# A change to a kernel

A Trainium2 kernel in raw Bass. Each change is traced through the code before it is run; then its result is given, and at the end why.

## The inputs

From the reference program:

~~~python
D_MODEL = 1024
BATCH = 1
SEQ = 256
DEPTH = 2
CTX_LEN = 256
GRID_W = 64
ROPE_BASE = 10000.0
NORM_EPS = 1e-6
LN_EPS = 1e-5
NEG_INF = -1e30
N_MOD = 9
FFN_RES = 0.5
D_FF = 2816
A_HEADS = 8
A_KV_HEADS = 2
A_HEAD_DIM = 64
A_WINDOW = 128
A_BLOCK = 128
B_CH = 512
B_KERNEL = 31
A_Q_W = A_HEADS * A_HEAD_DIM
A_KV_W = A_KV_HEADS * A_HEAD_DIM
AB_IN_W = A_Q_W + 2 * A_KV_W + 2 * B_CH
AB_OUT_W = A_Q_W + B_CH
C_HEADS = 8
C_Q_LORA = 256
C_KV_LORA = 256
C_NOPE = 128
C_ROPE = 64
C_V = 128
C_BLOCK = 128
kernel_name = "hybrid_prefix_dit_macaron_block"
_drawn_inputs = setup_inputs
def setup_inputs(seed: int = 0) -> dict:
    key = jax.random.key(seed)
    ks = jax.random.split(key, 32)
    f32 = jnp.float32
    n_even = (DEPTH + 1) // 2
    n_odd = DEPTH // 2
    def w(k, shape, fan_in, gain=1.0):
        return jax.random.normal(k, shape, f32) * (gain * fan_in ** -0.5)
    def ones_noise(k, shape):
        return 1.0 + 0.02 * jax.random.normal(k, shape, f32)
    def small(k, shape):
        return 0.02 * jax.random.normal(k, shape, f32)
    return {
        "x": jax.random.normal(ks[0], (BATCH, SEQ, D_MODEL), f32),
        "c": jax.random.normal(ks[1], (BATCH, D_MODEL), f32),
        "ctx": jax.random.normal(ks[2], (BATCH, CTX_LEN, D_MODEL), f32),
        "c_ctx": jax.random.normal(ks[3], (D_MODEL,), f32),
        "w_mod": w(ks[4], (DEPTH, D_MODEL, N_MOD * D_MODEL), D_MODEL, 0.5),
        "b_mod": small(ks[5], (DEPTH, N_MOD * D_MODEL)),
        "g_norm": ones_noise(ks[6], (DEPTH, 3, D_MODEL)),
        "ffn_w_in": w(ks[7], (DEPTH, 2, D_MODEL, 2 * D_FF), D_MODEL),
        "ffn_w_out": w(ks[8], (DEPTH, 2, D_FF, D_MODEL), D_FF),
        "ab_w_in": w(ks[9], (n_even, D_MODEL, AB_IN_W), D_MODEL),
        "a_sink": 0.5 * jax.random.normal(ks[10], (n_even, A_HEADS), f32),
        "b_w_dw": w(ks[11], (n_even, B_KERNEL, B_CH), B_KERNEL),
        "b_b_dw": small(ks[12], (n_even, B_CH)),
        "b_ln_g": ones_noise(ks[13], (n_even, B_CH)),
        "b_ln_b": small(ks[14], (n_even, B_CH)),
        "ab_w_out": w(ks[15], (n_even, AB_OUT_W, D_MODEL), AB_OUT_W),
        "c_w_dq": w(ks[16], (n_odd, D_MODEL, C_Q_LORA), D_MODEL),
        "c_g_q": ones_noise(ks[17], (n_odd, C_Q_LORA)),
        "c_w_uq": w(ks[18], (n_odd, C_Q_LORA, C_HEADS * (C_NOPE + C_ROPE)), C_Q_LORA),
        "c_w_dkv": w(ks[19], (n_odd, D_MODEL, C_KV_LORA + C_ROPE), D_MODEL),
        "c_g_kv": ones_noise(ks[20], (n_odd, C_KV_LORA)),
        "c_w_uk": w(ks[21], (n_odd, C_KV_LORA, C_HEADS * C_NOPE), C_KV_LORA),
        "c_w_uv": w(ks[22], (n_odd, C_KV_LORA, C_HEADS * C_V), C_KV_LORA),
        "c_w_o": w(ks[23], (n_odd, C_HEADS * C_V, D_MODEL), C_HEADS * C_V),
        "g_final": ones_noise(ks[24], (D_MODEL,)),
    }
def setup_inputs(seed=0):
    import zlib
    import numpy as np
    out = dict(_drawn_inputs(seed))
    spreads = {}
    factors = {'b_mod': 2.697,
     'g_norm': 8.0,
     'a_sink': 8.0,
     'b_b_dw': 28.725,
     'b_ln_g': 37.213,
     'b_ln_b': 41.964,
     'c_g_q': 8.0,
     'c_g_kv': 22.354,
     'g_final': 23.341}
    for name, (base, spread) in spreads.items():
        noise = np.random.default_rng([zlib.crc32(name.encode()), seed]).standard_normal(out[name].shape)
        drawn = base * np.exp(spread * noise) if base else spread * noise
        out[name] = __import__('jax').numpy.asarray(drawn.astype(out[name].dtype))
    for name, factor in factors.items():
        out[name] = (out[name] * factor).astype(out[name].dtype)
    return out
~~~

## The kernel

This version passes the check below. Parts that the changes do not touch are left out, as marked.

~~~python
from contextlib import ExitStack
import numpy as np
import concourse.bass as bass
from concourse import mybir
P = 128
D = 1024
DT = D // P
LAT, CTX = 256, 256
TOK = LAT + CTX
D_FF = 2816
GROUPS = (8, 8, 6)
SLAB = 2048
HALF = SLAB // 2
# ... lines 14 to 17 left out
NOPE, ROPE, C_V, LORA = 128, 64, 128, 256
N_MOD = 9
MODT = N_MOD * DT
# ... lines 21 to 23 left out
FFN_SLABS = sum(g + 4 for g in GROUPS)
W_FFN0 = 0
W_AB = W_FFN0 + FFN_SLABS
W_FFN1 = W_AB + 8 + 4
W_FFN2 = W_FFN1 + FFN_SLABS
# ... lines 29 to 33 left out
FFN_W = (W_FFN0, W_FFN1, W_FFN2, W_FFN3)
# ... lines 35 to 37 left out
B_AB = FFN_OUTS
B_MLA = 3 * FFN_OUTS + 4
# ... lines 40 to 46 stand in the diff
NORM_BASE, CALL = {}, {}
_n = _c = 0
# ... lines 49 to 54 left out
_n = 0
# ... lines 56 to 72 left out
def build(nc, tokens, cond, gain, cond_cols, vecs, consts, wmod, wstream, out):
    F32, F32R, I32 = mybir.dt.float32, mybir.dt.float32r, mybir.dt.int32
    ALU, ACT, AX = mybir.AluOpType, mybir.ActivationFunctionType, mybir.AxisListType
    ds = bass.ds
    with ExitStack() as ctx:
        def sb(name, shape, dt=F32, where=ctx):
            return where.enter_context(nc.sbuf_tensor(name, shape, dt))
        def sem(name):
            return ctx.enter_context(nc.semaphore(name))
        xT = sb("xT", [P, DT, TOK])
        a_hi = sb("a_hi", [P, DT, TOK], F32R)
        a_lo = sb("a_lo", [P, DT, TOK], F32R)
        h_hi = sb("h_hi", [P, 8, TOK], F32R)
        h_lo = sb("h_lo", [P, 8, TOK], F32R)
        raw = sb("raw", [P, 2, SLAB])
        w_hi = sb("w_hi", [P, 2, SLAB], F32R)
        w_lo = sb("w_lo", [P, 2, SLAB], F32R)
        with ExitStack() as wide:
            spare = sb("spare", [P, 2048], where=wide)
        latent_copies = sb("latent_copies", [P, 3, TOK])
        kr_even_hi = sb("kr_even_hi", [P, TOK], F32R)
        work = sb("work", [P, 4, TOK])
        with ExitStack() as norms:
            sq = sb("sq", [P, 2, TOK], where=norms)
            ss = sb("ss", [P, 2, TOK], where=norms)
# ... lines 98 to 127 left out
        ry = sb("ry", [P, 6])
        hv = sb("hv", [P, 6])
# ... lines 130 to 135 stand in the diff
        gate_rows = sb("gate_rows", [P, D + P])
        with ExitStack() as turned:
            ab_pt = sb("ab_pt", [P, 2, 2, TOK], where=turned)
            ab_v = sb("ab_v", [P, TOK], where=turned)
        with ExitStack() as first:
# ... lines 141 to 146 left out
            keys_lo = sb("keys_lo", [P, 2, TOK], F32R, where=first)
        q_hi = sb("q_hi", [P, 7, TOK], F32R)
        q_lo = sb("q_lo", [P, 7, TOK], F32R)
# ... lines 150 to 155 stand in the diff
        high_slabs = (w_hi[:, 0], w_hi[:, 1], h_hi[:, 4:8].rearrange("p a n -> p (a n)"))
        low_slabs = (w_lo[:, 0], w_lo[:, 1], h_lo[:, 4:8].rearrange("p a n -> p (a n)"))
# ... lines 158 to 160 left out
        sil, prod = work[:, 0:2], work[:, 2:4]
# ... lines 162 to 170 left out
        ps = [ctx.enter_context(nc.psum_tensor(f"ps{i}", [P, 512], F32)) for i in range(8)]
        OUTB = 4
# ... lines 173 to 175 left out
        AB_S_BANK, AB_O_BANK, LN_BANK = (0, 1), 2, 3
        GLU_BANKS = ((4, 5), (6, 7), (4, 5), (4, 5))
# ... lines 178 to 183 stand in the diff
        in_small = sem("in_small")
        raw_loaded = [sem(f"raw_loaded{i}") for i in range(3)]
        hi_ready = sem("hi_ready")
        lo_ready = sem("lo_ready")
        slab_done = sem("slab_done")
        mod_loaded = [sem(f"mod_loaded{i}") for i in range(4)]
        mod_first = sem("mod_first")
        mod_dots = sem("mod_dots")
# ... lines 192 to 208 left out
        pair_free = sem("pair_free")
        sil_ready = sem("sil_ready")
# ... lines 211 to 217 left out
        hhi_ready = sem("hhi_ready")
        hid_ready = sem("hid_ready")
        tile0_done = sem("tile0_done")
        out_free = [sem(f"out_free{i}") for i in range(2)]
# ... lines 222 to 262 left out
        stat_ready = sem("stat_ready")
        lat_copy = sem("lat_copy")
# ... lines 265 to 270 stand in the diff
        CONV_ADDS = THIRD_ADDS + POOL_TAPS - 1
        REST_FROM = TAPS + OWN_TAPS
# ... lines 273 to 299 left out
        LAST_TURNS = (LAST_PAIRS - 3) // 2
        LAST_STEPS = [(1 + c, 2 + 2 * c, 2 + 3 * c) for c in range(2)]
# ... lines 302 to 307 stand in the diff
            return [(slice(0, P), hi[:, i])], [(slice(0, P), hi[:, i], lo[:, i])]
        AB_LOWS = (((LOW, h_hi[LOW, 4], keys_lo[LOW, 0]), (HIGH, h_lo[HIGH, 4], keys_lo[HIGH, 1])),)
        AB_LOWS += tuple(((LOW, h_hi[LOW, t], h_hi[HIGH, t]), (HIGH, h_lo[HIGH, t], h_lo[LOW, t])) for t in range(4))
        AB_PIECES = [(0, 4, (slab_done, W_AB + 1))]
# ... lines 312 to 317 left out
        MLA_BANKS = ((6,), (0, 1), (4, 5), (0, 1), (4, 5), (2, 3), (6, 7), (4, 5), (2, 3), (0, 1), (6, 7), (2, 3))
# ... lines 319 to 328 left out
        MLA_PIECES = {}
        for i, parts in enumerate(MLA_STEPS):
            for t, (kind, n) in enumerate(parts):
                bank = ps[MLA_BANKS[i][t]]
# ... lines 333 to 335 left out
                elif kind == "q" and n >= 4:
                    even, odd = q_hi[:, n], q_lo[:, n]
# ... lines 338 to 382 left out
        block = ctx.enter_context(nc.Block())
        @block.sync
        def _(sp):
# ... lines 386 to 390 left out
            def mod_tile(n, slot, wait=None):
                if wait is not None:
                    sp.wait_ge(mod_dots, wait)
                sp.dma_start(mring[:, slot], wmod[ds(n, 1)].rearrange("a p n -> p (a n)")) \
                  .then_inc(mod_loaded[slot], 16)
# ... lines 396 to 410 left out
            def plain(w0, w2):
                for w in range(w0, w2):
                    slab(w, w % 2, w - 1)
            def both(w0, n0, turns):
                with sp.Fori(0, turns) as i:
                    for j in range(2):
                        for k in range(2):
                            n = i * 4 + (n0 + 2 * j + k)
                            mod_tile(n, 2 * j + k, n - 3)
                        w = i * 2 + (w0 + j)
                        slab(w, (w0 + j) % 2, w - 1)
            both(4, MOD_FIRST + 4, MOD_STEPS // 2 - 1)
            plain(W_FFN0 + 2 + MOD_STEPS, W_FFN1 + 4)
            n0 = MOD_FIRST + 2 * MOD_STEPS
# ... lines 425 to 442 stand in the diff
                    slab(w + j, (w1 + j) % 2, w + (j - 1))
            def last_slab(r, i=0):
                sp.dma_start(raws[last_place(r)], wstream[ds(i + (W_FFN3 + r), 1)].rearrange("a p n -> p (a n)")) \
                  .then_inc(raw_loaded[last_place(r)], 16)
            sp.wait_ge(lo_ready, W_FFN3 + 1)
            last_slab(2)
            sp.dma_start(gain_row, gain.partition_broadcast(P).rearrange("p a n -> p (a n)")).then_inc(in_gain, 16)
# ... lines 450 to 459 left out
        def _(pool):
# ... lines 461 to 467 left out
            def split_lo(w, slot):
                pool.wait_ge(hi_ready, w + 1)
                pool.tensor_tensor(w_lo[:, slot], raw[:, slot], w_hi[:, slot].bitcast(F32),
                                   ALU.subtract).then_inc(lo_ready, 1)
# ... lines 472 to 494 left out
            for i in range(len(AB_UNITS) + 6):
# ... lines 496 to 505 left out
                if i == 11:
                    slot = Q23 % 2
                    pool.wait_ge(query_hi, 1)
                    pool.tensor_tensor(w_lo[:, slot, SECOND_QUERY], raw[:, slot, SECOND_QUERY],
                                       w_hi[:, slot, SECOND_QUERY].bitcast(F32), ALU.subtract).then_inc(lo_ready, 1)
# ... lines 511 to 513 left out
                    add_taps(at, at + ADDS_AT[i])
                    at += ADDS_AT[i]
# ... lines 516 to 521 stand in the diff
            pool.memset(kr_odd_hi[LOW].bitcast(F32), 0.0).then_inc(kr_zeros, 1)
            pool.wait_ge(kr_zeros, 2)
            pool.wait_ge(lo_ready, W_MLA + 4)
# ... lines 525 to 527 left out
        def _(act):
            def split_hi(w, slot, base, i=None):
                value = 16 * (base // 2 + 1)
                act.wait_ge(raw_loaded[slot], value if i is None else i * 16 + value)
                act.activation(w_hi[:, slot], raw[:, slot], ACT.Copy).then_inc(hi_ready, 1)
# ... lines 533 to 571 left out
            def lat_tail(name, w, b):
                for j in range(4):
# ... lines 574 to 576 left out
                    for t in range(2):
                        act.wait_ge(out_free[t], b + j + 3)
                        square(name, 2 * j, xT[:, 2 * j + t, half(0)], sq[:, t, half(0)])
                if w + 5 < N_SLABS:
# ... lines 581 to 589 stand in the diff
                            act.activation(sil[:, (f + j) % 2, 0:nt], ps[2 * ((f + j) % 2)][:, 0:nt],
                                           ACT.Silu).then_inc(sil_ready, 1)
                            act.wait_ge(pair_free, i + (f + j + 3))
                            act.activation(h_hi[:, ds(i + j, 1), 0:nt].rearrange("p a n -> p (a n)"),
                                           prod[:, (f + j) % 2, 0:nt], ACT.Copy).then_inc(hhi_ready, 1)
                            act.wait_ge(raw_loaded[(w + j) % 2], i * 8 + 16 * ((w + j + 2) // 2 + 1))
                            act.activation(w_hi[:, (w + j) % 2], raw[:, (w + j) % 2],
                                           ACT.Copy).then_inc(hi_ready, 1)
                    w, f = w + size, f + size
# ... lines 599 to 611 stand in the diff
                    act.wait_ge(rope_full, TURNED.index((kind, n)) + 1)
                else:
# ... lines 614 to 898 left out
        def _(dve):
            count = [0]
            def link(ins):
                count[0] += 1
                ins.then_inc(chain, 1)
                dve.wait_ge(chain, count[0])
            def mod_dot(slot, value, n):
                dve.wait_ge(mod_loaded[slot], value)
                dve.wait_ge(mod_first, n + 1)
                dve.tensor_tensor_reduce(unread[:], mring[:, slot], cb[:, 0], 1.0, 0.0,
                                         ALU.mult, ALU.add, stage[:, 0, slot:slot + 1]).then_inc(mod_first, 1)
                dve.tensor_tensor_reduce(mring[:, slot], mring[:, slot], cb[:, 1], 1.0, 0.0, ALU.mult, ALU.add,
                                         stage[:, 1, slot:slot + 1]).then_inc(mod_dots, 1)
            def mod_store(n, done):
                dve.wait_ge(mod_dots, done)
                dve.tensor_copy(modc[:, :, ds(n, 4)], stage[:]).then_inc(mod_cols, 4)
                dve.wait_ge(mod_cols, done)
# ... lines 916 to 1054 left out
            def out_tiles(s, b, w, j, nt, i=None):
                k = (lambda x: x) if i is None else (lambda x: i + x)
                for t in range(2):
                    dve.wait_ge(*((slab_done, k(w + j + 1)) if t else (tile0_done, k(b + j + 1))))
                    bank = ps[OUTB + 2 * ((b + j) % 2) + t]
                    m = 2 * j + t if i is None else i * 2 + (2 * j + t)
                    for v in range(nt // LAT):
                        c = slice(v * LAT, (v + 1) * LAT)
                        if i is None:
                            x, g = xT[:, m, c], gate[:, s, v, m:m + 1]
                        else:
                            x, g = xT[:, ds(m, 1), c].rearrange("p a n -> p (a n)"), gate[:, s, v, ds(m, 1)]
                        last = dve.scalar_tensor_tensor(out=x, in0=bank[:, c], scalar=g, in1=x,
                                                        op0=ALU.mult, op1=ALU.add)
                    last.then_inc(out_free[t], 1)
            def split_lo(w, slot, i=None):
# ... lines 1071 to 1076 stand in the diff
                    dve.wait_ge(cond_ready, 2)
                sub = (0, 2, 3, 5)[s]
                w, f, b = FFN_W[s], s * FFN_STEPS, B_FFN[s]
# ... lines 1080 to 1104 stand in the diff
                        dve.wait_ge(mod_cols, n0)
# ... lines 1106 to 1111 stand in the diff
                            out_tiles(sub, b, w, j, nt, i)
                            split_lo(w + j + 2, (w + j) % 2, i)
                            if phase in mods:
# ... lines 1115 to 1136 left out
            def piece_low(kind, n):
                src, _, los, _ = MLA_PIECES[kind, n]
# ... lines 1139 to 1144 left out
            def dve_taps(first, last):
                for n in range(first, last):
# ... lines 1147 to 1164 left out
                    else:
                        ins = dve.scalar_tensor_tensor(out=whole if c == 1 and tap == TAPS - 1 else sums, in0=x, scalar=col,
# ... lines 1167 to 1190 left out
            def attention(units, u0, pt_hi_buf, pt_lo_buf, out_to):
                for i in range(len(units) + 6):
# ... lines 1193 to 1214 left out
                    if 5 <= i < 9:
# ... lines 1216 to 1219 left out
                        ins = dve.tensor_tensor(w_lo[:, rest % 2, part], raw[:, rest % 2, part],
# ... lines 1221 to 1473 left out
        def _(pe):
# ... lines 1475 to 1478 left out
            def weights(slot, c0, n=P):
                return w_hi[:, slot, c0:c0 + n], w_lo[:, slot, c0:c0 + n]
# ... lines 1481 to 1549 left out
                def product(t, k):
                    return passes(ps[OUTB + 2 * ((b + j) % 2) + t][:, 0:nt], *weights(slot, (t * kt + k) * P),
                                  *operand(k, slice(0, nt)), k == 0, k == kt - 1)
# ... lines 1553 to 1567 left out
            def both_tail(name, b, w, kt, operand, inputs):
# ... lines 1569 to 1589 left out
                def product(v, j, t):
                    c = half(v)
                    if v:
                        pe.wait_ge(lat_added, 4 * SPLIT.index(name) + 2 * (j - 2) + t + 1)
                    for k in range(kt):
                        last = passes(ps[OUTB + 2 * (j % 2) + t][:, c], *weights((w + j) % 2, (t * kt + k) * P),
                                      *operand(k, c), k == 0, k == kt - 1)
                    return last
                for j in range(2, 4):
                    pe.wait_ge(lo_ready, w + j + 1)
                    for t in range(2):
                        pe.wait_ge(out_free[t], b + j + 1)
                        product(0, j, t).then_inc(lat_done, 1)
                product(1, 2, 0).then_inc(tile0_done, 1)
                half_colsum(name, 0)
                product(1, 2, 1).then_inc(slab_done, 1)
# ... lines 1606 to 1638 stand in the diff
                            pe.wait_ge(hid_ready, f - size + k + 1)
                    if g == len(GROUPS) - 1:
# ... lines 1641 to 1648 left out
            def attention(units, u0, chunks, v, pt_buf, last_values, early_out):
                for i in range(len(units) + 5):
                    if i < len(units):
                        h, qts, _ = units[i]
# ... lines 1653 to 1657 left out
                        for n, (lhs, rhs) in enumerate(parts):
                            last = pe.matmul(ps[S_BANK[i % 3]][:], lhs, rhs, start=n == 0, stop=n == len(parts) - 1,
                                             skip_group_check=True)
# ... lines 1661 to 2134 left out
            pe.wait_ge(lo_ready, N_SLABS)
            for b in range(2):
                for j in range(2):
                    pe.wait_ge(hid_ready, f0 + f + j + 1)
                    for h in range(2):
                        last = row_product(f + j, r, b, h)
                        if j:
                            last.then_inc(row_done, 1)
# ... lines 2143 to 2155 stand in the diff
        slabs.append(part)
        at += size
    return slabs
# ... lines 2159 to 2163 left out
    for it in range(1, n // 2):
# ... lines 2165 to 2169 left out
def _stream(ffn_w_in, ffn_w_out, ab_w_in, w_dw, ab_w_out, c_w_dq, c_w_uq, c_w_dkv, c_w_uk, c_w_uv, c_w_o):
# ... lines 2171 to 2180 left out
    ab = [_pairs(wab, DT), taps.reshape(1, P, SLAB), _pairs(wq[:, half:], DT), _pairs(ab_w_out, DT)]
# ... lines 2182 to 2186 left out
    mla = [_pairs(c_w_dq, DT), _pairs(c_w_dkv[:, :LORA], DT),
           np.concatenate([kr, uq[:, :HALF]], axis=1)[None], uq[:, HALF:][None],
# ... lines 2189 to 2196 stand in the diff
    return a.reshape(-1, P).T
def _constants():
# ... lines 2199 to 2247 left out
~~~

## The check

Each version is built for the chip and then run in the instruction-level simulator with its race detector on. The run must end, and the outputs must be finite and agree with the reference within bounds. A version can fail by a data race, a semaphore race, a deadlock, NaN or inf, wrong values, a read of memory that it has not written, or a refusal by the build. The simulator fills memory that was never written with NaN and refuses most reads of bytes that still belong to an earlier tile.

## Change 1, to the kernel above

~~~diff
--- before.py
+++ after.py
@@ -40,7 +40,20 @@
 MOD_FIRST = 2 * DT
 WARM = 12
 MOD_STEPS = FFN_SLABS - 4
-MOD_PHASES = ((0, 1, 2, 3, 4), (0, 1, 2, 3, 4), (1,), ())
+MOD_PHASES = ((0, 1, 2, 3, 4), (0, 1, 2, 3, 4), (), ())
+LAST_MODS = 4
+FAST = ((), (), (1, 2), ())
+FAST_BASE = {}
+_n = 0
+for _s, _groups in enumerate(FAST):
+    for _g in _groups:
+        FAST_BASE[_s, _g] = _n
+        _n += GROUPS[_g]
+QUARTER = SLAB // 4
+RING = (slice(0, QUARTER), slice(QUARTER, 3 * QUARTER), slice(3 * QUARTER, 5 * QUARTER),
+        slice(5 * QUARTER, 7 * QUARTER))
+N_COMB, N_PROD = 5, 6
+T_ORDER, T_PLACE = (0, 2, 1, 3), (0, 1, 3, 2)
 NORMS = ("ffn0", "ab", "ln", "ffn1", "ffn2", "mla", "ckv", "ffn3", "final")
 NORM_TILES = {"ffn0": 2 * DT, "ab": 2 * DT, "ln": 4, "ffn1": 2 * DT, "ffn2": 2 * DT, "mla": 2 * DT, "ckv": 2}
 SPLIT = ("ab", "ffn1", "ffn2", "mla")
@@ -130,6 +143,10 @@
         hw = sb("hw", [P, 6])
         rt = sb("rt", [P, 6])
         squares = sb("squares", [P, 4])
+        with ExitStack() as fast:
+            t_hi = sb("t_hi", [P, 4, 4, LAT], F32R, where=fast)
+            t_lo = sb("t_lo", [P, 4, 4, LAT], F32R, where=fast)
+            extra = sb("extra", [P, 2, 3 * QUARTER], where=fast)
         with ExitStack() as padded:
             y_hi = sb("y_hi", [P, 2, LAT + 2 * PAD], F32R, where=padded)
             y_lo = sb("y_lo", [P, 2, LAT + 2 * PAD], F32R, where=padded)
@@ -150,6 +167,12 @@
         l_hi = sb("l_hi", [P, 3, TOK], F32R)
         l_lo = sb("l_lo", [P, 3, TOK], F32R)
         conv = spare[:].rearrange("p (c n) -> p c n", c=CT)
+        ring_hi = w_hi[:].rearrange("p a n -> p (a n)")
+        ring_lo = w_lo[:].rearrange("p a n -> p (a n)")
+        t_parts = tuple(x[:, c * 1024:(c + 1) * 1024]
+                        for x in (spare[:], work[:].rearrange("p a n -> p (a n)")) for c in range(2))
+        gate_copy1, neg_u2, neg_u3, gate2 = sq[:, 0, 0:LAT], sq[:, 0, LAT:TOK], sq[:, 1, 0:LAT], sq[:, 1, LAT:TOK]
+        up_sum = ss[:, 0]
         gate_row = gate_rows[:, 0:D]
         gain_row, result = mring[:, 0], mring[:, 1:3]
         raws = (raw[:, 0], raw[:, 1], spare[:])
@@ -178,6 +201,7 @@
         HALF_BANK = (2, 4)
         MOD_BANK = (4, 5)
         mod_rows_sb = ss[:, 1]
+        GATE1_BANK, GATE2_BANK, ODD_BANK, MID_BANK = (0, 1), 2, 3, 4
         in_tok = [sem(f"in_tok{i}") for i in range(4)]
         in_cond = sem("in_cond")
         in_rows = sem("in_rows")
@@ -265,6 +289,19 @@
         y_ready = [sem(f"y_ready{i}") for i in range(2)]
         kr_zeros = sem("kr_zeros")
         key_zeros = sem("key_zeros")
+        fast_loaded = [sem(f"fast_loaded{i}") for i in range(2)]
+        row_added = sem("row_added")
+        col_added = sem("col_added")
+        three_added = sem("three_added")
+        four_added = sem("four_added")
+        part_hi = sem("part_hi")
+        part_lo = sem("part_lo")
+        prod_done = sem("prod_done")
+        first_copied = sem("first_copied")
+        combined = sem("combined")
+        t_sum = sem("t_sum")
+        t_high = sem("t_high")
+        t_low = sem("t_low")
         stored = sem("stored")
         OWN_TAPS, PE_TAPS, POOL_TAPS = 20, 16, 5
         THIRD_ADDS = 2 * (TAPS - 1) - OWN_TAPS
@@ -302,6 +339,17 @@
         END_STEPS = [(it, 2 * it, 3 * it - 1) for it in range(1 + 2 * LAST_TURNS, LAST_PAIRS)]
         def row_bank(b, h):
             return ps[OUTB + 2 * b + h]
+        def token_part(x, b):
+            return x.rearrange("p (v b n) -> p b v n", v=2, b=2)[:, b]
+        def tile_part(x, kk, b):
+            return x[:, 4 * kk:4 * kk + 4].rearrange("p k (v b n) -> p b k v n", v=2, b=2)[:, b]
+        def part_view(x):
+            return x.rearrange("p (k v n) -> p k v n", k=4, v=2)
+        def part_source(part, p):
+            return (extra[:, p, 2 * QUARTER:3 * QUARTER], extra[:, p, 0:2 * QUARTER], raw[:, p, 0:2 * QUARTER],
+                    raw[:, p, 2 * QUARTER:SLAB])[part]
+        def value_at(i, factor, const):
+            return const if i is None else i * factor + const
         def first_sq(k):
             return (work[:, 0], work[:, 1], work[:, 2], work[:, 3], sq[:, 0], sq[:, 1], ss[:, 0], tap_buf[:])[k]
         def one_part(hi, lo, i):
@@ -425,18 +473,37 @@
             for j in range(4):
                 mod_tile(n0 + j, j, n0 + j - 3)
             both(W_FFN1 + 4, n0 + 4, MOD_STEPS // 2 - 1)
-            plain(W_FFN1 + 2 + MOD_STEPS, W_FFN2 + 2 + GROUPS[0])
+            plain(W_FFN1 + 2 + MOD_STEPS, W_FFN2 + 4)
             n0 += 2 * MOD_STEPS
             for j in range(4):
                 mod_tile(n0 + j, j, n0 + j - 3)
-            plain(W_FFN2 + 2 + GROUPS[0], W_FFN2 + 4 + GROUPS[0])
-            for j in range(2):
-                for k in range(2):
-                    n = n0 + 4 + 2 * j + k
-                    mod_tile(n, 2 * j + k, n - 3)
-                plain(W_FFN2 + 4 + GROUPS[0] + j, W_FFN2 + 5 + GROUPS[0] + j)
-            w1 = W_FFN2 + 6 + GROUPS[0]
-            assert n0 + 8 == 2 * MODT
+            both(W_FFN2 + 4, n0 + 4, 1)
+            assert n0 + 2 * LAST_MODS == 2 * MODT
+            def quarter_loads(w, p, wait):
+                def block(c):
+                    return wstream[ds(w, 1), :, c * QUARTER:(c + 1) * QUARTER].rearrange("a p n -> p (a n)")
+                sp.wait_ge(lo_ready, wait)
+                sp.dma_start(extra[:, p, 2 * QUARTER:3 * QUARTER], block(2)).then_inc(fast_loaded[p], 16)
+                sp.dma_start(extra[:, p, QUARTER:2 * QUARTER], block(3)).then_inc(fast_loaded[p], 16)
+                sp.dma_start(raw[:, p, QUARTER:2 * QUARTER], block(3)).then_inc(fast_loaded[p], 16)
+                sp.dma_start(raw[:, p].rearrange("p (a n) -> p a n", n=QUARTER)[:, 0::2],
+                             wstream[ds(w, 1), :, 0:2 * QUARTER].rearrange("a p (b n) -> p (a b) n", b=2)) \
+                  .then_inc(raw_loaded[p], 16)
+            def fast_loads(w0, size):
+                with sp.Fori(0, size - 1, 2) as i:
+                    for j in range(2):
+                        quarter_loads(i + (w0 + j), (w0 + j) % 2, i + (w0 + j - 1))
+            w1 = W_FFN2 + 6
+            for g, size in enumerate(GROUPS):
+                if g in FAST[2]:
+                    if g == FAST[2][0]:
+                        sp.wait_ge(mod_dots, 2 * MODT)
+                    fast_loads(w1, size)
+                    plain(w1 + size, w1 + size + 4)
+                    w1 += size + 4
+                else:
+                    plain(w1, W_FFN2 + size + 4)
+                    w1 = W_FFN2 + size + 4
             assert (w1 - W_FFN3) % 2 == 0
             with sp.Fori(w1, W_FFN3 + 1, 2) as w:
                 for j in range(2):
@@ -516,6 +583,26 @@
                 if i == LN_UNIT:
                     pool.wait_ge(ln_sum, 1)
                     split_lo(W_AB + 9, (W_AB + 9) % 2)
+            def weight_sums(n, p, i=None):
+                pool.wait_ge(fast_loaded[p], value_at(i, 24, 48 * (n // 2 + 1)))
+                pool.wait_ge(raw_loaded[p], value_at(i, 8, fast_raw[p]))
+                pool.dma_start(extra[:, p, QUARTER:2 * QUARTER], extra[:, p, 2 * QUARTER:3 * QUARTER],
+                               accum_op=ALU.add).then_inc(col_added, 16)
+                pool.dma_start(raw[:, p, QUARTER:2 * QUARTER], raw[:, p, 0:QUARTER],
+                               accum_op=ALU.add).then_inc(row_added, 16)
+                pool.wait_ge(col_added, value_at(i, 16, 16 * (n + 1)))
+                pool.tensor_tensor(extra[:, p, 0:QUARTER], extra[:, p, QUARTER:2 * QUARTER], raw[:, p, 0:QUARTER],
+                                   ALU.add).then_inc(three_added, 1)
+                pool.wait_ge(three_added, value_at(i, 1, n + 1))
+                pool.tensor_tensor(raw[:, p, 3 * QUARTER:SLAB], extra[:, p, 0:QUARTER],
+                                   raw[:, p, 2 * QUARTER:3 * QUARTER], ALU.add).then_inc(four_added, 1)
+            for s, groups in enumerate(FAST):
+                for g in groups:
+                    w = FFN_W[s] + sum(size + 4 for size in GROUPS[:g])
+                    fast_raw = [16 * ((w + p) // 2 + 1) for p in range(2)]
+                    with pool.Fori(0, GROUPS[g] - 1, 2) as i:
+                        for p in range(2):
+                            weight_sums(FAST_BASE[s, g] + p, p, i)
             pool.wait_ge(lo_ready, W_MLA + 2)
             pool.memset(kr_even_hi[HIGH].bitcast(F32), 0.0).then_inc(kr_zeros, 1)
             pool.wait_ge(kr_zeros, 1)
@@ -581,9 +668,86 @@
                     act.wait_ge(slab_done, w + 4)
                     split_hi(w + 5, (w + 1) % 2, w + 5)
                     modulated(name, 0)
+            def part_high(part, n, w, p, i=None):
+                if part == 0:
+                    act.wait_ge(fast_loaded[p], value_at(i, 24, 48 * (n // 2 + 1)))
+                if part == 1:
+                    act.wait_ge(three_added, value_at(i, 1, n + 1))
+                if part == 2:
+                    act.wait_ge(row_added, value_at(i, 16, 16 * (n + 1)))
+                if part == 3:
+                    act.wait_ge(four_added, value_at(i, 1, n + 1))
+                act.activation(ring_hi[:, RING[part]], part_source(part, p), ACT.Copy) \
+                   .then_inc(hi_ready if part == 3 else part_hi, 1)
+            def fast_step(w, f, n, q, i=None, ahead=True):
+                p = n % 2
+                act.wait_ge(prod_done, value_at(i, N_PROD, N_PROD * n + 1))
+                act.activation(gate_copy1, ps[GATE1_BANK[p]][:, 0:LAT], ACT.Copy).then_inc(first_copied, 1)
+                if ahead:
+                    part_high(0, n + 1, w + 1, 1 - p, i)
+                    act.wait_ge(prod_done, value_at(i, N_PROD, N_PROD * n + 3))
+                    part_high(1, n + 1, w + 1, 1 - p, i)
+                    act.wait_ge(prod_done, value_at(i, N_PROD, N_PROD * n + 5))
+                    part_high(2, n + 1, w + 1, 1 - p, i)
+                else:
+                    act.wait_ge(prod_done, N_PROD * n + 4)
+                    split_hi(w + 1, (w + 1) % 2, w + 1)
+                act.wait_ge(prod_done, value_at(i, N_PROD, N_PROD * n + 6))
+                act.activation(sil[:, p, 0:LAT], ps[GATE1_BANK[p]][:, 0:LAT], ACT.Silu)
+                act.wait_ge(slab_done, value_at(i, 1, w + 1))
+                if ahead:
+                    part_high(3, n + 1, w + 1, 1 - p, i)
+                else:
+                    split_hi(w + 2, w % 2, w + 2)
+                act.wait_ge(combined, value_at(i, N_COMB, N_COMB * n + 5))
+                act.activation(sil[:, p, LAT:TOK], gate2, ACT.Silu).then_inc(sil_ready, 1)
+                act.wait_ge(pair_free, value_at(i, 1, f + 3))
+                dst = h_hi[:, q] if i is None else h_hi[:, ds(i + q, 1)].rearrange("p a n -> p (a n)")
+                act.activation(dst, prod[:, p], ACT.Copy).then_inc(hhi_ready, 1)
+            def fast_group(w, f, n, size):
+                with act.Fori(0, size - 3, 2) as i:
+                    for j in range(2):
+                        fast_step(w + j, f + j, n + j, j, i)
+                for q in (size - 2, size - 1):
+                    fast_step(w + q, f + q, n + q, q, None, q < size - 1)
+            def plain_outs(s, g, w, b):
+                if g + 1 not in FAST[s]:
+                    with act.Fori(0, 3, 2) as i:
+                        for j in range(2):
+                            act.wait_ge(slab_done, i + (w + j + 1))
+                            act.wait_ge(raw_loaded[(w + j) % 2], i * 8 + 16 * ((w + j + 2) // 2 + 1))
+                            act.activation(w_hi[:, (w + j) % 2], raw[:, (w + j) % 2],
+                                           ACT.Copy).then_inc(hi_ready, 1)
+                    return w + 4, b + 4
+                for j in range(2):
+                    act.wait_ge(slab_done, w + j + 1)
+                    split_hi(w + j + 2, (w + j) % 2, w + j + 2)
+                    if j == 1 and g + 1 == FAST[s][0]:
+                        for c in range(4):
+                            act.wait_ge(t_sum, c + 1)
+                            act.activation(t_hi[:, T_ORDER[c]].rearrange("p k n -> p (k n)"),
+                                           t_parts[T_PLACE[c]], ACT.Copy).then_inc(t_high, 1)
+                n = FAST_BASE[s, g + 1]
+                act.wait_ge(slab_done, w + 3)
+                part_high(0, n, w + 4, 0)
+                part_high(1, n, w + 4, 0)
+                act.wait_ge(slab_done, w + 4)
+                part_high(2, n, w + 4, 0)
+                part_high(3, n, w + 4, 0)
+                if g + 1 == FAST[s][0]:
+                    act.wait_ge(t_low, 4)
+                return w + 4, b + 4
             def ffn(s, nt, tail):
                 w, f, b = FFN_W[s], s * FFN_STEPS, B_FFN[s]
                 for g, size in enumerate(GROUPS):
+                    if g in FAST[s]:
+                        fast_group(w, f, FAST_BASE[s, g], size)
+                        w, f = w + size, f + size
+                        if g == len(GROUPS) - 1:
+                            tail(w, b)
+                        else:
+                            w, b = plain_outs(s, g, w, b)
+                        continue
                     with act.Fori(0, size - 1, 2) as i:
                         for j in range(2):
                             act.wait_ge(slab_done, i + (w + j + 1))
@@ -599,13 +763,7 @@
                     if g == len(GROUPS) - 1:
                         tail(w, b)
                         continue
-                    with act.Fori(0, 3, 2) as i:
-                        for j in range(2):
-                            act.wait_ge(slab_done, i + (w + j + 1))
-                            act.wait_ge(raw_loaded[(w + j) % 2], i * 8 + 16 * ((w + j + 2) // 2 + 1))
-                            act.activation(w_hi[:, (w + j) % 2], raw[:, (w + j) % 2],
-                                           ACT.Copy).then_inc(hi_ready, 1)
-                    w, b = w + 4, b + 4
+                    w, b = plain_outs(s, g, w, b)
             def piece_high(kind, n):
                 src, his, _, (s, value) = MLA_PIECES[kind, n]
                 if (kind, n) in TURNED:
@@ -1071,6 +1229,89 @@
                 dve.wait_ge(hi_ready, w + 1 if i is None else i + (w + 1))
                 dve.tensor_tensor(w_lo[:, slot], raw[:, slot], w_hi[:, slot].bitcast(F32),
                                   ALU.subtract).then_inc(lo_ready, 1)
+            def part_low(part, n, w, p, i=None):
+                if part == 3:
+                    dve.wait_ge(hi_ready, value_at(i, 1, w + 1))
+                else:
+                    dve.wait_ge(part_hi, value_at(i, 3, 3 * n + part + 1))
+                dve.tensor_tensor(ring_lo[:, RING[part]], part_source(part, p), ring_hi[:, RING[part]].bitcast(F32),
+                                  ALU.subtract).then_inc(lo_ready if part == 3 else part_lo, 1)
+            def hidden_low(f, p, q, i=None):
+                dve.wait_ge(hhi_ready, value_at(i, 1, f + 1))
+                if i is None:
+                    hi, lo = h_hi[:, q], h_lo[:, q]
+                else:
+                    hi, lo = (x[:, ds(i + q, 1)].rearrange("p a n -> p (a n)") for x in (h_hi, h_lo))
+                dve.tensor_tensor(lo, prod[:, p], hi.bitcast(F32), ALU.subtract).then_inc(hid_ready, 1)
+            def fast_step(w, f, n, q, i=None, ahead=True, behind=True):
+                p = n % 2
+                def product(k):
+                    dve.wait_ge(prod_done, value_at(i, N_PROD, N_PROD * n + k))
+                def earlier(k):
+                    dve.wait_ge(combined, value_at(i, N_COMB, N_COMB * n + k))
+                if ahead:
+                    part_low(0, n + 1, w + 1, 1 - p, i)
+                product(2)
+                dve.wait_ge(first_copied, value_at(i, 1, n + 1))
+                dve.tensor_tensor(neg_u2, ps[ODD_BANK][:, 0:LAT], gate_copy1, ALU.subtract).then_inc(combined, 1)
+                if behind:
+                    hidden_low(f - 1, 1 - p, q - 1, i)
+                product(3)
+                earlier(1)
+                dve.tensor_tensor(neg_u3, neg_u2, ps[MID_BANK][:, 0:LAT], ALU.subtract).then_inc(combined, 1)
+                if ahead:
+                    part_low(1, n + 1, w + 1, 1 - p, i)
+                product(4)
+                earlier(2)
+                dve.tensor_tensor(up_sum[:, 0:LAT], neg_u3, ps[ODD_BANK][:, 0:LAT], ALU.subtract).then_inc(combined, 1)
+                product(5)
+                dve.tensor_tensor(up_sum[:, LAT:TOK], neg_u3, ps[GATE2_BANK][:, 0:LAT],
+                                  ALU.subtract).then_inc(combined, 1)
+                if ahead:
+                    part_low(2, n + 1, w + 1, 1 - p, i)
+                else:
+                    split_lo(w + 1, (w + 1) % 2)
+                dve.wait_ge(slab_done, value_at(i, 1, w + 1))
+                dve.tensor_tensor(gate2, ps[GATE2_BANK][:, 0:LAT], neg_u2, ALU.subtract).then_inc(combined, 1)
+                if ahead:
+                    part_low(3, n + 1, w + 1, 1 - p, i)
+                dve.wait_ge(sil_ready, value_at(i, 1, f + 1))
+                earlier(4)
+                dve.tensor_tensor(prod[:, p].rearrange("p (v b n) -> p b v n", v=2, b=2),
+                                  sil[:, p].rearrange("p (b v n) -> p b v n", v=2, b=2),
+                                  up_sum.rearrange("p (b v n) -> p b v n", v=2, b=2), ALU.mult).then_inc(pair_free, 1)
+            def fast_group(w, f, n, size):
+                fast_step(w, f, n, 0, None, True, False)
+                fast_step(w + 1, f + 1, n + 1, 1)
+                with dve.Fori(0, size - 5, 2) as i:
+                    for j in range(2, 4):
+                        fast_step(w + j, f + j, n + j, j, i)
+                for q in (size - 2, size - 1):
+                    fast_step(w + q, f + q, n + q, q, None, q < size - 1)
+                hidden_low(f + size - 1, (n + size - 1) % 2, size - 1)
+                split_lo(w + size + 1, (w + size + 1) % 2)
+            def token_sums(j):
+                p0, p1, p2, p3 = (part_view(x) for x in t_parts)
+                if j == 0:
+                    for dst, kk, b in ((p0, 0, 0), (p1, 0, 1), (p3, 1, 1)):
+                        last = dve.tensor_tensor(dst, tile_part(a_hi[:].bitcast(F32), kk, b),
+                                                 tile_part(a_lo[:].bitcast(F32), kk, b), ALU.add)
+                    link(last)
+                    dve.tensor_tensor(p0, p0, p1, ALU.subtract).then_inc(t_sum, 1)
+                else:
+                    dve.tensor_tensor(p1, p3, p1, ALU.subtract).then_inc(t_sum, 1)
+                    link(dve.tensor_tensor(p2, tile_part(a_hi[:].bitcast(F32), 1, 0),
+                                           tile_part(a_lo[:].bitcast(F32), 1, 0), ALU.add))
+                    dve.tensor_tensor(p3, p3, p0, ALU.add).then_inc(t_sum, 1)
+                    dve.wait_ge(t_sum, 3)
+                    dve.tensor_tensor(p2, p3, p2, ALU.subtract).then_inc(t_sum, 1)
+            def token_lows():
+                for c in range(4):
+                    dve.wait_ge(t_high, c + 1)
+                    k = T_ORDER[c]
+                    dve.tensor_tensor(t_lo[:, k].rearrange("p k n -> p (k n)"), t_parts[T_PLACE[c]],
+                                      t_hi[:, k].rearrange("p k n -> p (k n)").bitcast(F32),
+                                      ALU.subtract).then_inc(t_low, 1)
             def ffn(s, nt, tail, n0=0, finals=()):
                 mods = MOD_PHASES[s]
                 if s == 0:
@@ -1080,25 +1321,31 @@
                 dve.wait_ge(lo_ready, w + 2)
                 phase = 0
                 for g, size in enumerate(GROUPS):
-                    with dve.Fori(0, size - 1, 2) as i:
-                        for j in range(2):
-                            slot = (f + j) % 2
-                            dve.wait_ge(sil_ready, i + (f + j + 1))
-                            dve.tensor_tensor(prod[:, slot, 0:nt], sil[:, slot, 0:nt], ps[2 * slot + 1][:, 0:nt],
-                                              ALU.mult).then_inc(pair_free, 1)
-                            if phase in mods:
-                                mod_dot(2 * j, i * 8 + 16 * (n0 // 4 + 1), i * 2 + (n0 + 2 * j))
-                            dve.wait_ge(hhi_ready, i + (f + j + 1))
-                            hi = h_hi[:, ds(i + j, 1), 0:nt].rearrange("p a n -> p (a n)").bitcast(F32)
-                            lo = h_lo[:, ds(i + j, 1), 0:nt].rearrange("p a n -> p (a n)")
-                            dve.tensor_tensor(lo, prod[:, slot, 0:nt], hi, ALU.subtract).then_inc(hid_ready, 1)
-                            split_lo(w + j + 2, (w + j) % 2, i)
-                            if phase in mods:
-                                mod_dot(2 * j + 1, i * 8 + 16 * (n0 // 4 + 1), i * 2 + (n0 + 2 * j + 1))
-                        if phase in mods:
-                            mod_store(i * 2 + n0, i * 2 + (n0 + 4))
-                    if phase in mods:
-                        n0 += 2 * size
+                    if g in FAST[s]:
+                        fast_group(w, f, FAST_BASE[s, g], size)
+                    turns = [] if g in FAST[s] else [(0, size, phase in mods)]
+                    if (s, g) == (2, 0):
+                        turns = [(0, LAST_MODS, True), (LAST_MODS, size, False)]
+                    for q0, q1, dots in turns:
+                        with dve.Fori(0, q1 - q0 - 1, 2) as i:
+                            for j in range(2):
+                                slot = (f + j) % 2
+                                dve.wait_ge(sil_ready, i + (f + q0 + j + 1))
+                                dve.tensor_tensor(prod[:, slot, 0:nt], sil[:, slot, 0:nt], ps[2 * slot + 1][:, 0:nt],
+                                                  ALU.mult).then_inc(pair_free, 1)
+                                if dots:
+                                    mod_dot(2 * j, i * 8 + 16 * (n0 // 4 + 1), i * 2 + (n0 + 2 * j))
+                                dve.wait_ge(hhi_ready, i + (f + q0 + j + 1))
+                                hi = h_hi[:, ds(i + (q0 + j), 1), 0:nt].rearrange("p a n -> p (a n)").bitcast(F32)
+                                lo = h_lo[:, ds(i + (q0 + j), 1), 0:nt].rearrange("p a n -> p (a n)")
+                                dve.tensor_tensor(lo, prod[:, slot, 0:nt], hi, ALU.subtract).then_inc(hid_ready, 1)
+                                split_lo(w + q0 + j + 2, (w + j) % 2, i)
+                                if dots:
+                                    mod_dot(2 * j + 1, i * 8 + 16 * (n0 // 4 + 1), i * 2 + (n0 + 2 * j + 1))
+                            if dots:
+                                mod_store(i * 2 + n0, i * 2 + (n0 + 4))
+                        if dots:
+                            n0 += 2 * (q1 - q0)
                     phase += 1
                     w, f = w + size, f + size
                     if g < len(finals) and finals[g]:
@@ -1106,6 +1353,25 @@
                         finalize(*finals[g])
                     if g == len(GROUPS) - 1:
                         tail(sub, w, b)
+                        continue
+                    if g + 1 in FAST[s]:
+                        first = g + 1 == FAST[s][0]
+                        for j in range(2):
+                            out_tiles(sub, b, w, j, nt)
+                            split_lo(w + j + 2, (w + j) % 2)
+                            if first:
+                                token_sums(j)
+                        n = FAST_BASE[s, g + 1]
+                        out_tiles(sub, b, w, 2, nt)
+                        if first:
+                            token_lows()
+                        part_low(0, n, w + 4, 0)
+                        part_low(1, n, w + 4, 0)
+                        out_tiles(sub, b, w, 3, nt)
+                        part_low(2, n, w + 4, 0)
+                        part_low(3, n, w + 4, 0)
+                        phase += 1
+                        w, b = w + 4, b + 4
                         continue
                     with dve.Fori(0, 3, 2) as i:
                         for j in range(2):
@@ -1606,33 +1872,77 @@
                 token_spread(CALL[name], HALF_BANK[0], 0, 2)
                 product(1, 3, 0).then_inc(tile0_done, 1)
                 product(1, 3, 1).then_inc(slab_done, 1)
+            def plain_slab(w, f, nt, i):
+                p, slot = f % 2, w % 2
+                pe.wait_ge(hi_ready, i + (w + 1))
+                pe.wait_ge(pair_free, i + (f + 1))
+                for t in range(2):
+                    bank = ps[2 * p + t][:, 0:nt]
+                    for k in range(DT):
+                        hi, _ = weights(slot, t * HALF + k * P)
+                        pe.matmul(bank, hi, a_hi[:, k, 0:nt], start=k == 0, stop=False, skip_group_check=True)
+                        pe.matmul(bank, hi, a_lo[:, k, 0:nt], start=False, stop=False, skip_group_check=True)
+                pe.wait_ge(lo_ready, i + (w + 1))
+                for t in range(2):
+                    bank = ps[2 * p + t][:, 0:nt]
+                    for k in range(DT):
+                        _, lo = weights(slot, t * HALF + k * P)
+                        last = pe.matmul(bank, lo, a_hi[:, k, 0:nt], start=False, stop=k == DT - 1,
+                                         skip_group_check=True)
+                last.then_inc(slab_done, 1)
+            def fast_slab(w, f, n, i):
+                p = n % 2
+                gate1, gate2_bank, odd, mid = (ps[c][:, 0:LAT] for c in (GATE1_BANK[p], GATE2_BANK, ODD_BANK, MID_BANK))
+                def plain_part(kk, b):
+                    return lambda x, k: token_part(x[0][:, 4 * kk + k], b)
+                def sum_part(c):
+                    return lambda x, k: x[1][:, c, k]
+                def comb(k):
+                    pe.wait_ge(combined, i * N_COMB + (N_COMB * n + k))
+                def product(r, bank, moving, start, end):
+                    ready = (0, 1, 1, 2, 2, 3, 3)[r]
+                    for high in (True, False):
+                        if r in (0, 1, 3, 5):
+                            if ready == 3:
+                                pe.wait_ge(hi_ready if high else lo_ready, i + (w + 1))
+                            else:
+                                pe.wait_ge(part_hi if high else part_lo, i * 3 + (3 * n + ready + 1))
+                        for k in range(4):
+                            c0 = r * QUARTER + k * P
+                            for x in ((a_hi, t_hi), (a_lo, t_lo)) if high else ((a_hi, t_hi),):
+                                last = pe.matmul(bank, (ring_hi if high else ring_lo)[:, c0:c0 + P], moving(x, k),
+                                                 start=start and high and k == 0 and x[0] is a_hi,
+                                                 stop=end and not high and k == 3, skip_group_check=True)
+                    last.then_inc(slab_done if r == 6 else prod_done, 1)
+                pe.wait_ge(pair_free, i + (f + 1))
+                product(0, gate1, plain_part(0, 0), True, False)
+                product(1, odd, sum_part(1), True, True)
+                product(2, mid, sum_part(2), True, True)
+                comb(1)
+                product(3, odd, sum_part(3), True, True)
+                pe.wait_ge(pair_free, i + (f + 2))
+                product(4, gate2_bank, sum_part(0), True, False)
+                pe.wait_ge(first_copied, i + (n + 1))
+                product(5, gate1, plain_part(1, 0), False, True)
+                comb(4)
+                product(6, gate2_bank, plain_part(1, 1), False, True)
             def ffn(s, name, nt, tail):
                 w, f, b = FFN_W[s], s * FFN_STEPS, B_FFN[s]
                 for g, size in enumerate(GROUPS):
                     if g == 0 and s:
                         pe.wait_ge(pair_free, f + 2)
                         head(name, w)
-                    with pe.Fori(0 if g else 2, size - 1, 2) as i:
-                        for j in range(2):
-                            p, slot = (f + j) % 2, (w + j) % 2
-                            pe.wait_ge(hi_ready, i + (w + j + 1))
-                            pe.wait_ge(pair_free, i + (f + j + 1))
-                            for t in range(2):
-                                bank = ps[2 * p + t][:, 0:nt]
-                                for k in range(DT):
-                                    hi, _ = weights(slot, t * HALF + k * P)
-                                    pe.matmul(bank, hi, a_hi[:, k, 0:nt], start=k == 0, stop=False,
-                                              skip_group_check=True)
-                                    pe.matmul(bank, hi, a_lo[:, k, 0:nt], start=False, stop=False,
-                                              skip_group_check=True)
-                            pe.wait_ge(lo_ready, i + (w + j + 1))
-                            for t in range(2):
-                                bank = ps[2 * p + t][:, 0:nt]
-                                for k in range(DT):
-                                    _, lo = weights(slot, t * HALF + k * P)
-                                    last = pe.matmul(bank, lo, a_hi[:, k, 0:nt], start=False, stop=k == DT - 1,
-                                                     skip_group_check=True)
-                            last.then_inc(slab_done, 1)
+                    if g in FAST[s]:
+                        pe.wait_ge(out_free[0], b + 1)
+                        if g == FAST[s][0]:
+                            pe.wait_ge(t_low, 4)
+                        with pe.Fori(0, size - 1, 2) as i:
+                            for j in range(2):
+                                fast_slab(w + j, f + j, FAST_BASE[s, g] + j, i)
+                    else:
+                        with pe.Fori(0 if g else 2, size - 1, 2) as i:
+                            for j in range(2):
+                                plain_slab(w + j, f + j, nt, i)
                     w, f = w + size, f + size
                     def hidden(k, f=f, size=size):
                         if k >= size - 4:
@@ -2143,13 +2453,16 @@
 def _tiles(w, rows, width):
     k, m = w.shape
     return w.reshape(rows, P, m // width, width).transpose(2, 1, 0, 3)
-def _ffn_slabs(w_in, w_out):
+def _ffn_slabs(w_in, w_out, fast=()):
     n = D_FF // P
     gate_up = _tiles(w_in, DT, P).reshape(2, n, P, HALF)
     w_out = _tiles(w_out, n, P)
     slabs, at = [], 0
-    for size in GROUPS:
-        slabs.append(gate_up[:, at:at + size].transpose(1, 2, 0, 3).reshape(size, P, SLAB))
+    for g, size in enumerate(GROUPS):
+        part = gate_up[:, at:at + size].transpose(1, 2, 0, 3).reshape(size, P, SLAB)
+        if g in fast:
+            part = part.reshape(size, P, 4, QUARTER)[:, :, (3, 1, 0, 2)].reshape(size, P, SLAB)
+        slabs.append(part)
         part = w_out[:, :, at:at + size].reshape(4, 2, P, size * P).transpose(0, 2, 1, 3).reshape(4, P, 2 * size * P)
         if part.shape[2] < SLAB:
             part = np.concatenate([part, np.zeros((4, P, SLAB - part.shape[2]), part.dtype)], axis=2)
@@ -2189,8 +2502,9 @@
            _tiles(c_w_uk, 2, P).transpose(1, 0, 2, 3).reshape(1, P, SLAB),
            c_w_uv.reshape(2, P, D).transpose(1, 0, 2).reshape(1, P, SLAB),
            _pairs(c_w_o, DT)]
-    slabs = (_ffn_slabs(ffn_w_in[0, 0], ffn_w_out[0, 0]) + ab
-             + _ffn_slabs(ffn_w_in[0, 1], ffn_w_out[0, 1]) + _ffn_slabs(ffn_w_in[1, 0], ffn_w_out[1, 0])
+    slabs = (_ffn_slabs(ffn_w_in[0, 0], ffn_w_out[0, 0], FAST[0]) + ab
+             + _ffn_slabs(ffn_w_in[0, 1], ffn_w_out[0, 1], FAST[1])
+             + _ffn_slabs(ffn_w_in[1, 0], ffn_w_out[1, 0], FAST[2])
              + mla + _last_slabs(ffn_w_in[1, 1], ffn_w_out[1, 1]))
     return np.concatenate(slabs, axis=0)
 def _columns(a):
~~~

### Trace

1. The diff, hunk by hunk.
   - Constants: `MOD_PHASES`, `LAST_MODS`, `FAST` (s=2, groups 1 and 2), `FAST_BASE`, `RING`, `T_ORDER`, `T_PLACE`.
   - Buffers: `t_hi`, `t_lo`, `extra` in an ExitStack that closes. Views `ring_hi/lo`, `t_parts` (spare, work), `gate_copy1`, `neg_u2`, `neg_u3`, `gate2` (sq), `up_sum` (ss).
   - Banks 0 to 4 get new roles. Thirteen semaphore names are added.
   - SP: `quarter_loads`, and modulation tiles moved. Pool: `weight_sums` with accumulating DMAs.
   - ACT: `part_high`, `fast_step`, `plain_outs`. DVE: `part_low`, `fast_step`, `token_sums`, `token_lows`, split turns. PE: `fast_slab`.
   - Host: quarters permuted (3,1,0,2) in fast groups.

2. Is the arithmetic right? Blocks 0..3 hold U1, G1, G0, U0. `extra` becomes (G0+U0+U1, G0+U0, G0). `raw` becomes (U1, U0+U1, G1, sum of four). Ring products r=0..6 are therefore G0, G0+U0+U1, G0+U0, U1, U0+U1, G1, sum. The token sums are t0=B00-B01, t1=B11+B00-B01, t2=B11-B01, t3=t1-B10. `neg_u2` = r1-r0, `neg_u3` = neg_u2-r2, up0 = neg_u3-r3, up1 = neg_u3-r4, gate1 = r0+r5, gate2 = r4+r6-neg_u2. This is Winograd's form with the up rows negated, and the signs agree. `T_ORDER`/`T_PLACE` send parts 0,1,3,2 to t 0,2,1,3, which matches.

3. Do slots and parities agree? W_FFN2 = 80, so the fast groups start at slabs 92 and 104, with n = 0 and 8 and f = 52 and 60. All are even, so `p = n % 2` is both the raw slot and `w % 2`. `fast_raw` gives 16*(92//2+1)=752 for p=0, rising 8 per i, which steps by 16 per two slabs. One `raw_loaded` DMA per slab matches. `fast_loaded` gets 48 per slab, and 24 per i matches.

4. Is the ring overwritten too soon? RING is 0:Q, Q:3Q, 3Q:5Q, 5Q:7Q of 8Q. ACT waits `N_PROD * n + 1`, `+ 3`, `+ 5` and then `slab_done` before parts 0, 1, 2, 3; these are the ends of r0, r2, r4, r6, the last readers. The last slab writes 0:4Q after prod 4 (r0 to r3) and 4Q:8Q after `slab_done`. Each low half follows its `part_hi`, or `hi_ready` for part 3 and for the last slab's `split_lo`. Closed.

5. PSUM banks. ODD (3) is rewritten by r3 after `comb(1)`. The next slab's r1 and r2 follow `comb(4)` of this slab, hence the reads of ODD and MID. GATE2 is rewritten by r4 after `pair_free` f+2, the product of the previous slab, which follows its fifth combination. r6 follows `comb(4)`. r5 follows `first_copied`. MID is bank 4, an output bank, closed by `pe.wait_ge(out_free[0], b + 1)`. The Trainium skill makes two engines on one bank a collision; these waits keep them apart.

6. `token_sums` writes `work`, which is sil and prod. Before it, DVE had waited `hhi_ready` for the last slab, so ACT's reads of prod were over. ACT writes sil only after `act.wait_ge(t_low, 4)`, and DVE's next prod follows `token_lows`. The RAW on p3 is covered by `wait_ge(t_sum, 3)` and on p2 by `link`. Closed.

7. Does a cycle arise? DVE's first act in a step is `part_low(0, n+1)`, which needs ACT's part 0 after prod 6n+1; PE produces that from slab n's own parts. SP loads slab w+1 after `lo_ready` w, the lows up to slab w-1, so the loads run ahead. At the last slab, ACT's `split_hi(w + 1)` needs prod 4, which precedes DVE's `split_lo(w+1)`. No cycle appears. Modulation: 4 tiles plus `both(..., 1)` make 8 = 2*LAST_MODS, as asserted.

8. Space: t_hi and t_lo are 16 KiB each and extra 12 KiB. The stack closes, so later tensors overlay it. The deciding sizes and the users of `gate_rows` and similar are left out, so no verdict rests there.

9. Pool's accumulating DMAs. `col_added`: Pool waits `value_at(i, 16, 16 * (n + 1))` in the same slab, so the next increments start afterwards. Does `row_added` have the same protection? The DMA increments by 16, and the only wait is ACT's `row_added, value_at(i, 16, 16 * (n + 1))`. Pool issues row n, waits on `col_added` and `three_added`, then goes to slab n+1 without any wait on row n.

10. Does something else hold row n+1 back until row n lands? Row n+1 follows `fast_loaded` and `raw_loaded` of slab n+1. Take n=0, w=92. SP loads slab 93 after `lo_ready` 92, meaning lows through slab 91. None of those comes from slab 92's row sum. Pool's three and four sums for n=0 read `extra`, `raw[0:Q]` and `raw[2Q:3Q]`, not `raw[Q:2Q]`. So row 0 (slot 0) and row 1 (slot 1) can both be in flight on one semaphore. In the middle, n=4: row 5 needs lows through slab 95, that is n=3, again not row 4. Row n+2 does need slab n complete, so exactly two can overlap.

11. What follows? The Trainium skill's DMA page says the 16 comes from engines that finish independently, that two in-flight DMAs sharing a semaphore can satisfy a wait before the first has landed, and that one queue does not order them. ACT's wait for 16 at n=0 may be met by a mix of row 0 and row 1 increments, and part 2 would copy `raw[:, 0, Q:2Q]` before its sum is whole. No printed line orders the two. The slot-indexed `fast_loaded` and `raw_loaded` do not have this, because slab n+2 waits for slab n.

12. Forecast: the arithmetic, ring and banks close. The open point is the single `row_added` shared by two unordered DMAs, met at the first fast pair. A semaphore race is expected. The residual doubt is whether that overlap is judged real when the two DMAs come from one queue.

Verdict before the run: it fails with a semaphore race (chance of passing: 35 in 100).

### Result

The version failed with a semaphore race.

~~~text
SemaphoreRace: Activation (I-1942) waits for semaphore $199 row_added >= 16, which can be met by Pool (I-743) (incremented it to 16) and also by Pool (I-757) (incremented it to 32): on hardware the wait may pass after either.
~~~

## Trying a fix

Steps 9 to 11 found this fault: `row_added` ($199) gets 16 from I-743 and 16 from I-757, unordered, while Activation waits for 16. A repair must order each row increment after the previous one; a Pool wait, as on `col_added`, does so without another semaphore.

~~~diff
--- before.py
+++ after.py
@@ -597,4 +597,5 @@
                 pool.tensor_tensor(raw[:, p, 3 * QUARTER:SLAB], extra[:, p, 0:QUARTER],
                                    raw[:, p, 2 * QUARTER:3 * QUARTER], ALU.add).then_inc(four_added, 1)
+                pool.wait_ge(row_added, value_at(i, 16, 16 * (n + 1)))
             for s, groups in enumerate(FAST):
                 for g in groups:
~~~

Pool now issues row n+1 only after counting all 16 increments of row n, so each later increment is ordered after those that Activation's wait counts. The row transfer depends on nothing Pool does later, so the wait adds no cycle, and no semaphore or space is added. Rows 8 to 13 continue the same count. The remaining risk is a second fault hidden behind the first, such as an overlay or wrong values. Chance of passing: 80 in 100.

The patched version passed the check.

The run confirms that the added Pool wait on `row_added` removes the race and leads to no other failure in the check; the patched version was not run on a chip. The patch cures the fault. It gives up the overlap of the row DMAs of slabs n and n+1, and holds back the next column DMA. "A repair must order each row increment" is too strong: one semaphore per slot would also do, since slab n+2 is loaded only after the lows of slab n, which follow Activation's wait for row n.

## Why change 1 failed

For a wait for at least a count, an increment that it did not count is safe when it is ordered after the wait, or after the increments that the wait counted. The Trainium skill's DMA page gives the ground: the engines of one DMA finish independently, and two DMAs in flight on one semaphore can fill a count before the first has landed.

Before the change, the printed slab loads counted on `raw_loaded`, one semaphore per slot. A chip could be harmed: part 2 may be copied before its sum has landed (not run).

The trace in hindsight. The forecast was right, and steps 9 to 11 decided it. Recounted: w=92 and 104, n=0 and 8, f=52 and 60, and 752 all agree with the code. Step 8 left the space total open because of left-out lines; the patched version has the same tensors, so the build and the check accept the overlay. The doubt in step 12 is settled: one queue does not order the two DMAs' writes, and the checker counts both increments.

To carry over. When two DMAs raise one semaphore and a wait counts only the first, check that the second's increments are ordered after that wait, or after the increments that it counts. If neither holds, add one of these orders, for example by a wait on the issuing engine, or give each in-flight slot its own semaphore.
